# A change to a kernel

A Trainium2 kernel in raw Bass. Each change is traced through the code before it is run; then its result is given, and at the end why.

## The inputs

From the reference program:

~~~python
D_MODEL = 1024
BATCH = 1
SEQ = 256
DEPTH = 2
N_A_LAYERS = DEPTH // 2
N_B_LAYERS = DEPTH - N_A_LAYERS
PLE_DIM = 256
D_FF = 2816
EPS = 1e-6
N_SUBNORMS = 8
MLSTM_HEADS = 4
MLSTM_DV = D_MODEL // MLSTM_HEADS
MLSTM_DK = MLSTM_DV // 2
MLSTM_CHUNK = 128
MLSTM_QK_W = MLSTM_HEADS * MLSTM_DK
MLSTM_IN = 2 * MLSTM_QK_W + 2 * D_MODEL + 2 * MLSTM_HEADS
DIFF_HEAD_DIM = 64
DIFF_HEADS = D_MODEL // (2 * DIFF_HEAD_DIM)
Q_BLOCK = 128
DEPTH_2 = 1
D_CONV = D_MODEL
CONV_WIDTH = 3
N_HEADS = 16
HEAD_DIM = 64
D_ATTN = N_HEADS * HEAD_DIM
ATTN_PATTERNS = ((128, 1), (512, 4), (2048, 16))
QB = 128
IN_COLS = 4 * D_CONV + 4 * D_ATTN + 2 * D_MODEL
_drawn_inputs = setup_inputs
def setup_inputs(seed=0):
    out = dict(first_inputs(seed))
    for name, value in second_inputs(seed + 1).items():
        if name != "x":
            out[name + "_2"] = value
    return out
def setup_inputs(seed=0):
    import zlib
    import numpy as np
    out = dict(_drawn_inputs(seed))
    spreads = {}
    factors = {'norm_g_2': 8.0, 'b_merge_2': 42.401, 'final_g_2': 7.35, 'w_out_attn_2': 3.569}
    for name, (base, spread) in spreads.items():
        noise = np.random.default_rng([zlib.crc32(name.encode()), seed]).standard_normal(out[name].shape)
        drawn = base * np.exp(spread * noise) if base else spread * noise
        out[name] = jnp.asarray(drawn.astype(out[name].dtype))
    for name, factor in factors.items():
        out[name] = (out[name] * factor).astype(out[name].dtype)
    return out
~~~

## The kernel

This version passes the check below. Parts that the changes do not touch are left out, as marked.

~~~python
import math
from contextlib import ExitStack
import numpy as np
import concourse.bass as bass
from concourse import mybir
F32 = mybir.dt.float32
F32R = mybir.dt.float32r
BF16 = mybir.dt.bfloat16
I32 = mybir.dt.int32
ALU = mybir.AluOpType
ACT = mybir.ActivationFunctionType
AX = mybir.AxisListType.X
P = 128
# ... lines 14 to 26 left out
LOW_LAST = ("F0", "F1", "F2", "F3", "MI", "MO", "DQ", "DO", "P0", "P1", "KV")
# ... lines 28 to 35 left out
AH, AD = 16, 64
LCOLS = 3 * P
FFN_SLOTS = 3 * NIT
_N = dict(F0=FFN_SLOTS, MI=12, MO=4, F1=FFN_SLOTS, P0=5, KV=8, F2=FFN_SLOTS, DQ=4, DO=4,
          F3=FFN_SLOTS, P1=5, HI=40, HC=4, HA=4, HO=4)
S = {}
_at = 0
for _k, _v in _N.items():
    S[_k] = _at
    _at += _v
TOTAL = _at
T = {k: i for i, k in enumerate(("F0", "MI", "MO", "F1", "P0", "KV", "F2", "DQ", "DO", "F3", "P1",
                                 "HI", "HC", "HA", "HO"))}
PRE = dict(F0=0, MI=1, F1=2, P0=3, KV=4, F2=4, DQ=5, F3=6, P1=7, HI=8)
POST = dict(F0=0, MO=1, F1=2, P0=3, F2=4, DO=5, F3=6, P1=7)
FINAL_SUM = 17
FFN_NO = dict(F0=0, F1=1, F2=2, F3=3)
GAIN = dict(F0=0, MI=16, F1=32, P0=48, F2=64, DQ=80, F3=96, P1=112, KV=128, HI=136)
# ... lines 54 to 68 left out
def sum_no(j, t):
    if j == 2 * POST["F2"] + 1 and t:
# ... lines 71 to 85 left out
def psum_units(u):
    return u + 1 - 4 * sum(u >= 4 * T[q] for q in ("F2", "HC", "HA"))
def scaled_units(u):
    return psum_units(u) - 4 * sum(u >= 4 * T[q] for q in ("MO", "DO"))
def program(nc, A, out):
    ctx = ExitStack()
    with ctx:
        def sb(name, shape, dt=F32):
            return ctx.enter_context(nc.sbuf_tensor(name, shape, dt))
        def sem(name):
            return ctx.enter_context(nc.semaphore(name))
# ... lines 97 to 100 left out
        xT_hi, xT_lo = xT[:, :, 0, :], xT[:, :, 1, :]
# ... lines 102 to 122 left out
        rel = sb("rel", [P, LCOLS])
        times = sb("times", [P, LCOLS])
        ARENA = 13856
        arena = sb("arena", [P, ARENA])
        def area(at, *shape):
            n = int(np.prod(shape))
            assert at + n <= ARENA, (at, shape)
            v = arena[:, at:at + n]
# ... lines 131 to 146 left out
        xF = area(5632, 8, 256)
# ... lines 148 to 171 left out
        at = 1024
        m_g = area(at, TILES, 8)
        (m_e, m_l, m_lf, m_b, m_a, m_mx, m_negmx, m_last, m_lrow, m_exp0, m_exp1, m_den, m_rden, m_hssq, m_hmean,
         m_hz, m_prev, m_n, m_qn_den) = (area(at + 16 + 8 * i, 8 if i < 16 else 4) for i in range(19))
# ... lines 176 to 183 left out
        h_zT = area(10240, 8, 256)
        h_sc = area(12288, 2, LCOLS)
        h_pb = [area(13056, 6, P), tables]
        h_pT = hidden_T[:].rearrange("p f k c -> p (f k c)").bitcast(F32)[:, 0:4 * LCOLS].rearrange(
# ... lines 188 to 190 left out
        h_mx = area(13824, 2, 4)
        h_den = area(13832, 4, 2)
        h_rden = area(13840, 8, 2)
        h_o_blocks = [area(at, 1024) for at in (6144, 7168)]
        h_oT = area(4096, 8, 256)
# ... lines 196 to 206 left out
        h_blocks = {c: area(at, 1024) for c, at in ((0, 8192), (1, 9216), (2, 10240), (3, 11264), (7, 11264),
# ... lines 208 to 211 left out
        iota_i = arena[:, 8448:8448 + LCOLS].bitcast(I32)
        iand_i = arena[:, 8832:8832 + 2 * LCOLS].bitcast(I32)
        build = area(9600, 4, LCOLS)
# ... lines 215 to 217 left out
        gu = ctx.enter_context(nc.psum_tensor("gu", [P, TILES, 512], F32))
        tb = ctx.enter_context(nc.psum_tensor("tb", [P, 2, 512], F32))
# ... lines 220 to 232 left out
        t_lo_ready = sem("t_lo_ready")
# ... lines 234 to 255 left out
        gcol_in_psum = sem("gcol_in_psum")
        gcol_ready = sem("gcol_ready")
        p_landed = sem("p_landed")
        pt_in_psum = sem("pt_in_psum")
        pt_hi_ready = sem("pt_hi_ready")
        pt_lo_ready = sem("pt_lo_ready")
        gate_ready = sem("gate_ready")
        hb_ready = sem("hb_ready")
        out_ready = sem("out_ready")
        out_half_ready = sem("out_half_ready")
        out_landed = sem("out_landed")
        f_sums = sem("f_sums")
        f_root = sem("f_root")
        f_gained = sem("f_gained")
        kv_copied = sem("kv_copied")
        xf_copied = sem("xf_copied")
        xf_scaled = sem("xf_scaled")
        k_blocks_turned = sem("k_blocks_turned")
        k_bounced = sem("k_bounced")
        kt_landed = sem("kt_landed")
        def pair(c, t):
            return (gu[:, t, :], acc[:, t, 0:512], acc[:, t, 512:1024])[c % 3]
        def x_count(n, t, half):
# ... lines 279 to 284 stand in the diff
            if q in ("KV", "HI", "HA", "HO", "DO") or (q in ("P0", "P1", "DQ") and t):
                return acc[:, t, 512 * half:512 * half + 512]
            return tb[:, half, :]
        def scaled_bank(q, t, half):
            return tb[:, half, :] if q == "KV" and t else t_bank(q, t, half)
        D_STEPS = 12
        D_LAST = (1, 3, 7, 11)
        def d_step(i):
            return (0, (2 * i, 2 * i + 1)) if i < 4 else (1, (i - 4,))
        def d_maxima(i):
            return 4 * (i + 1) if i < 4 else 16 + 2 * (i - 3)
        d_small = gu[:, 1, :]
        def ht_count(f, n, t=0):
            return (NIT + 1) * f + n + 1 + t
        def turned_count(f, n, t=0):
            return 4 * f + (3 + t if n == NIT - 1 else min(n, 1) + 1)
        def row_count(f, n, per, i):
            return per * ((NIT - 3) * f + n - 2) + i + 1
        def gate_rows(j):
            return (gu[:, 0, :], tb[:, 1, :])[j]
        def up_rows(j):
            return (gu[:, 1, :], tb[:, 0, :])[j]
        def h_rows(n):
# ... lines 308 to 351 left out
        d_negmax = sem("d_negmax")
        d_exped = sem("d_exped")
        d_dif_ready = sem("d_dif_ready")
        d_dt_in_psum = sem("d_dt_in_psum")
        d_dt_ready = sem("d_dt_ready")
        d_o_in_psum = sem("d_o_in_psum")
        d_o_ready = sem("d_o_ready")
        d_y_ready = sem("d_y_ready")
        h_evac = sem("h_evac")
        h_unit_turned = sem("h_unit_turned")
        h_unit_stored = sem("h_unit_stored")
        h_unit_landed = sem("h_unit_landed")
        h_scores = sem("h_scores")
        h_negmax = sem("h_negmax")
        h_exped = sem("h_exped")
        h_p_ready = sem("h_p_ready")
        h_blocks_turned = sem("h_blocks_turned")
        h_bounced = sem("h_bounced")
        h_pt_landed = sem("h_pt_landed")
        h_pv_in_psum = sem("h_pv_in_psum")
        h_o_ready = sem("h_o_ready")
        h_silu = sem("h_silu")
# ... lines 374 to 379 stand in the diff
        h_bm_landed = sem("h_bm_landed")
        h_gpre = sem("h_gpre")
        h_sig = sem("h_sig")
        h_m_ready = sem("h_m_ready")
        f_gain_landed = sem("f_gain_landed")
        block = ctx.enter_context(nc.Block())
        @block.sync
        def _(sp):
            def small_loads():
                sp.dma_start(rows2[0:8], A["kv_norm"].rearrange("(k c) -> k c", c=P)).then_inc(rows2_landed, 16)
                sp.dma_start(rows2[8:16], A["norm_g_2"][0].rearrange("(k c) -> k c", c=P)
                             ).then_inc(rows2_landed, 16)
                sp.dma_start(rows2[16:40], A["conv_w_2"][0].rearrange("w (k c) -> (w k) c", c=P)
                             ).then_inc(rows2_landed, 16)
                sp.dma_start(p_nat, A["p"][0, 0].rearrange("(t p) c -> p t c", p=P)).then_inc(p_landed, 16)
                sp.dma_start(bg_bc[:], A["mlstm_b_gates"].broadcast_to([P, 8])).then_inc(wg_landed, 16)
                sp.dma_start(wg_raw[:], A["mlstm_w_in"][0].rearrange("(k p) c -> p k c", p=P)[:, :, 3072:3080]
                             ).then_inc(wg_landed, 16)
            def load(slot, halves):
                if slot.turn is None and slot.s == 1:
                    sp.wait_ge(x_landed[0], 16)
                    sp.dma_start(x[:, 1, :], A["x"][0, tok(1), :]).then_inc(x_landed[1], 16)
# ... lines 402 to 476 left out
            def load_o(half):
                sp.wait_ge(h_o_stored, 64 * (half + 1))
                sp.dma_start(h_oT[:, 4 * half:4 * half + 4].rearrange("p k (t a) -> p (k t) a", t=TILES),
# ... lines 480 to 519 left out
            ffn("F2", A["w_ffn_in"][1, 0], A["w_ffn_out"][1, 0], amid=store_keys)
# ... lines 521 to 526 left out
            linear(S["HC"], A["w_out_conv_2"][0], both, after=after_hc)
            linear(S["HA"], A["w_out_attn_2"][0], both)
# ... lines 529 to 536 left out
        def _(pool):
            pool.iota(iota_i[:, 0:P], pattern=[[-1, P]], base=256, channel_multiplier=1).then_inc(iota_ready, 1)
            pool.iota(iota_i[:, P:LCOLS], pattern=[[-1, 2 * P]], base=256 + P,
# ... lines 540 to 551 left out
            pool.affine_select(out=causal[:, P:LCOLS], in_=causal[:, P:LCOLS], compare_op=ALU.is_ge, fill=FAR,
# ... lines 553 to 577 left out
        def _(act):
            linked = [0]
            def link(ins):
                linked[0] += 1
                ins.then_inc(act_link, 1)
                act.wait_ge(act_link, linked[0])
            def round_hi(slot):
# ... lines 585 to 587 left out
                nc.scalar.copy(w_hi[:, slot.spl, :], w_raw[:, slot.raw, :]).then_inc(hi_ready, 1)
# ... lines 589 to 596 left out
                    act.wait_ge(sums_ready, sum_no(j, t))
                nc.scalar.activation(squares[:], src, ACT.Square,
                                     accum_out=ssq[:, 2 * j + t:2 * j + t + 1]).then_inc(sums_ready, 1)
            def pre_sum(name, t):
                m = PRE[name]
                if m == 0:
                    act.wait_ge(x_landed[t], 16)
                else:
                    act.wait_ge(x_ready, x_count(m - 1, t, 1))
                sum_of(2 * m, t, x[:, t, :])
            def keep_raw(t, half):
                nc.scalar.copy(xF[:, 4 * half:4 * half + 4, tok(t)],
                               t_bank("KV", t, half).rearrange("p (k c) -> p k c", k=4)).then_inc(xf_copied, 1)
            def t_hi(q, t, halves=(0, 1)):
                if q == "KV" and t == 0:
                    for half in halves:
                        act.wait_ge(t_in_psum, psum_units(4 * T[q] + 2 * t + half))
                        keep_raw(t, half)
                for half in halves:
                    u = 4 * T[q] + 2 * t + half
                    hi = xT_hi[:, 4 * half:4 * half + 4, tok(t)]
                    b = scaled_bank(q, t, half).rearrange("p (k c) -> p k c", k=4)
# ... lines 619 to 624 stand in the diff
                        act.wait_ge((tile0_used, slot_used)[t], S["F2"])
                        act.wait_ge(xf_scaled, half + 1)
                        nc.scalar.copy(hi, xF[:, 4 * half:4 * half + 4, tok(t)]).then_inc(t_hi_ready, 1)
                        continue
                    if q in GAIN:
                        act.wait_ge(t_scaled, scaled_units(u))
                        nc.scalar.copy(hi, b).then_inc(t_hi_ready, 1)
                        continue
                    act.wait_ge(t_in_psum, psum_units(u))
                    if q == "DO":
                        nc.scalar.activation(hi, b, ACT.Copy, scale=subln).then_inc(t_hi_ready, 1)
                    elif q in T_FACTOR:
                        nc.scalar.activation(hi, b, ACT.Copy, scale=T_FACTOR[q]).then_inc(t_hi_ready, 1)
                    else:
                        nc.scalar.copy(hi, b).then_inc(t_hi_ready, 1)
            def boundary(following, post_sum, between=lambda: None, late=lambda: None):
                post_sum(0)
                between()
                t_hi(following, 0)
                late()
                if following == "DQ":
                    pre_sum(following, 0)
# ... lines 647 to 664 left out
            def ffn(name, following):
# ... lines 666 to 669 left out
                def iteration(n, a, has_down):
                    b = a.plus(1)
                    def silu(t):
# ... lines 673 to 675 left out
                        else:
                            if name == "F2":
# ... lines 678 to 689 left out
                    if n < NIT - 1:
                        silu(1)
                        if n == 0 and name == "F0":
# ... lines 693 to 695 left out
                            nc.scalar.copy(wg_hi[:], wg_raw[:]).then_inc(wg_split, 1)
# ... lines 697 to 699 left out
                        nc.scalar.copy(hT_hi, tb[:, 0, :].rearrange("p (k c) -> p k c", k=2)
# ... lines 701 to 704 left out
                    def hidden_hi(t):
                        act.wait_ge(ht_in_psum, turned_count(f, n, t))
                        nc.scalar.copy((hT_hi, xT_hi)[t][:, 0:2, tok(t)],
# ... lines 708 to 716 left out
                def skewed_two():
# ... lines 718 to 725 left out
                    def turned(n):
                        act.wait_ge(ht_in_psum, turned_count(f, n))
                        nc.scalar.copy(hT_hi, tb[:, 0, :].rearrange("p (k c) -> p k c", k=2)
# ... lines 729 to 747 left out
                def by_rows(n, i, a):
# ... lines 749 to 755 left out
                    for j in range(2):
                        act.wait_ge(h_ready, i * 4 + (2 * NIT * f + 2 * n + j + 1))
                        nc.scalar.copy(h_rows(n)[0][:, j, :], up_rows(j)[:, 0:2 * P]).then_inc(row_hi_ready, 1)
# ... lines 759 to 762 left out
            def p_hi(layer):
                act.wait_ge(pt_in_psum, layer + 1)
                nc.scalar.copy(pT_hi, (acc[:, 1, 0:512], tb[:, 1, :])[layer].rearrange("p (k c) -> p k c", k=2)
# ... lines 766 to 791 left out
            def mlstm():
# ... lines 793 to 806 left out
                def turned_qk(i):
                    for w in (2 * i, 2 * i + 1):
                        act.wait_ge(m_pl_in_psum, w + 1)
                        dst = (m_qT, m_kT)[w // 2][:, :, tok(w % 2)]
                        nc.scalar.copy(dst, tb[:, w % 2, :].rearrange("p (h c) -> p h c", h=MH)
# ... lines 812 to 826 left out
                nc.scalar.copy(m_C.rearrange("p (a b) -> p a b", a=2), gu[:]).then_inc(m_state_ready, 1)
# ... lines 828 to 831 left out
                def turned_p(t):
                    act.wait_ge(m_pt_in_psum, t + 1)
                    nc.scalar.copy(m_PT[t], tb[:, t, :]).then_inc(m_pt_ready, 1)
# ... lines 835 to 860 left out
            def diff():
# ... lines 862 to 873 left out
                def exps(i):
                    t, hh = d_step(i)
                    act.wait_ge(d_negmax, d_maxima(i))
                    st = dstat[:, i % 2, :]
                    n, w = len(hh), P * (t + 1)
                    for a in range(2):
                        for k in range(n):
                            c = n * a + k
                            e = sc_[:, i % 2, 256 * a + w * k:256 * a + w * k + w]
                            ins = nc.scalar.activation(e, e, ACT.Exp, scale=-1.0, bias=st[:, c:c + 1],
                                                       accum_out=st[:, 4 + c:5 + c])
                    ins.then_inc(d_exped, 1)
                def turned(i):
# ... lines 887 to 889 left out
                    nc.scalar.copy(difT[:, i % 2, :], tb[:, 1, 0:256]).then_inc(d_dt_ready, 1)
# ... lines 891 to 950 left out
            def hybrid():
                m, s0 = PRE["HI"], S["HI"]
                def r(t):
                    return rstd[:, 2 * m + t:2 * m + t + 1]
                def store_heads(m):
                    act.wait_ge(h_blocks_turned, 2 * m + 2)
                    pieces = h_bounce[m % 2].rearrange("n (j b) (i a) -> b (n j) i a", j=4, i=4)
                    for i in range(4):
                        act.dma_start(pieces[:, :, i, :],
                                      h_pb[m % 2][32 * i:32 * i + 32].rearrange("b n (j a) -> b (n j) a", j=4)
                                      ).then_inc(h_bounced, 16)
                def load_heads(m):
                    if m >= 2:
                        act.wait_ge(h_pv_in_psum, 2 * m - 2)
                    if m:
                        act.wait_ge(h_pt_landed, 16 * m)
                    act.wait_ge(h_bounced, 64 * (m + 1))
                    act.dma_start(h_pT[:, m % 2], h_bounce[m % 2].rearrange("n p c -> p n c")).then_inc(h_pt_landed, 16)
                def step(k):
                    if k >= 4 and k % 2 == 0 and k // 2 - 2 < AH // 2:
                        load_heads(k // 2 - 2)
                    if k >= 3 and k % 2 == 1 and k // 2 - 1 < AH // 2:
                        store_heads(k // 2 - 1)
                    h = k
                    if h < AH:
# ... lines 976 to 982 stand in the diff
                steps = 0
                for c in range(20):
                    for j in range(2):
                        if 2 * c + j >= 2 and c < 18:
                            ahead(At(s0 + 2 * c + j))
                        if c >= 5 and steps < H_STEPS:
                            step(steps)
                            steps += 1
                    if c in (10, 12, 14, 15):
                        act.wait_ge(rstd_ready, 2 * m + 2)
                        for t in range(TILES):
                            act.wait_ge((tile0_used, slot_used)[t], s0 + 2 * c + 2)
                            act.wait_ge(h_unit_turned, H_S_FREE[c] + t)
                            nc.scalar.activation(h_s[:, H_PLACE[c], t, :], acc[:, t, 512 * (c % 2):512 * (c % 2) + 512],
                                                 ACT.Silu, scale=r(t)).then_inc(h_silu, 1)
                    if c == 15:
                        act.wait_ge(h_scores, AH)
                        act.dma_start(h_bm[0], A["b_merge_2"][:, 0:D].broadcast_to([P, D])).then_inc(h_bm_landed, 16)
                    if c == 17:
                        for cc in (16, 17):
                            for t in range(TILES):
                                g = h_gc[:, t, 512 * (cc % 2):512 * (cc % 2) + 512]
                                act.wait_ge(h_gpre, 2 * (cc - 16) + t + 1)
                                nc.scalar.activation(g, g, ACT.Sigmoid).then_inc(h_sig, 1)
                ahead(At(s0 + 36))
                ahead(At(s0 + 37))
                act.wait_ge(h_conv, 8)
                act.wait_ge(h_bm_landed, 16)
                act.dma_start(h_bm[1], A["b_merge_2"][:, D:2 * D].broadcast_to([P, D])).then_inc(h_bm_landed, 16)
# ... lines 1012 to 1018 stand in the diff
                        ahead(At(s0 + 38))
                        ahead(At(s0 + 39))
                    act.wait_ge(h_gpre, 4 + 2 * t + 2)
                    nc.scalar.activation(h_ga[:, t, :], h_ga[:, t, :], ACT.Sigmoid).then_inc(h_sig, 1)
                act.dma_start(f_gain, A["final_g_2"].rearrange("(o d) -> o d", o=1).broadcast_to([P, D])
                              ).then_inc(f_gain_landed, 16)
                ahead(At(S["HC"]))
                ahead(At(S["HC"] + 1))
                ahead(At(S["HC"] + 2))
                ahead(At(S["HC"] + 3))
                t_hi("HA", 0)
                for j in range(2):
                    ahead(At(S["HA"] + j))
                t_hi("HA", 1)
                for j in range(2, 4):
                    ahead(At(S["HA"] + j))
                t_hi("HO", 0)
                t_hi("HO", 1)
                for t in range(TILES):
                    for half in range(2):
                        cols = slice(512 * half, 512 * half + 512)
                        act.wait_ge(x_ready, x_count(8, t, half))
# ... lines 1041 to 1047 left out
            def first_hi(part):
                act.wait_ge(raw_landed[0], At(0).raw_count())
                cols = slice(512 * part, 512 * part + 512)
                nc.scalar.copy(w_hi[:, 0, cols], w_raw[:, 0, cols]
# ... lines 1052 to 1077 left out
            for half in range(2):
                act.wait_ge(t_scaled, scaled_units(4 * T["KV"] + 2 + half))
# ... lines 1080 to 1092 left out
            t_hi("F2", 0)
            ahead(At(S["KV"] + 7))
            t_hi("F2", 1)
            ahead(At(S["F2"]))
            ffn("F2", "DQ")
# ... lines 1098 to 1106 left out
        def _(dve):
            linked = [0]
            def link(ins):
                linked[0] += 1
                ins.then_inc(dve_link, 1)
                dve.wait_ge(dve_link, linked[0])
            v = nc.vector
            def rsqrt_steps(sums, mean, z, tmp, inv_n, root=None):
                link(v.tensor_scalar(mean, sums, inv_n, EPS, ALU.mult, ALU.add))
                link(v.tensor_scalar(z.bitcast(I32), mean.bitcast(I32), -0.5, MAGIC, ALU.mult, ALU.add))
# ... lines 1117 to 1119 left out
                        link(v.tensor_scalar(z, tmp, c, z, ALU.subtract, ALU.mult))
                    else:
                        link(v.tensor_tensor(tmp, z, mean, ALU.mult))
                        link(v.tensor_tensor(tmp, tmp, z, ALU.mult))
                        to = z if root is None or c < 768.0 else root
                        link(v.scalar_tensor_tensor(to, tmp, c, z, ALU.subtract, ALU.mult))
            def norm_steps(j, t):
                i = 2 * j + t
                dve.wait_ge(sums_ready, sum_no(j, t) + 1)
                rsqrt_steps(ssq[:, i:i + 1], meansq[:, i:i + 1], zed[:, i:i + 1], nt_[:, 0:1], 1.0 / D)
            def gain_of(q, half):
                g = GAIN[q] + 4 * half
                return gcol[:, g:g + 4].unsqueeze(2).broadcast_to([P, 4, P])
            def t_units(q, t, halves=(0, 1), amid=None):
                def scale(u):
                    dve.wait_ge(t_in_psum, psum_units(u))
                    if q == "KV" and t == 0:
                        dve.wait_ge(xf_copied, u % 2 + 1)
                    kc, to = (b.rearrange("p (k c) -> p k c", k=4)
                              for b in (t_bank(q, t, u % 2), scaled_bank(q, t, u % 2)))
                    v.tensor_tensor(to, kc, gain_of(q, u % 2), ALU.mult).then_inc(t_scaled, 1)
                def low(u):
# ... lines 1142 to 1149 stand in the diff
                    if q in T_FACTOR:
                        factor = subln if q == "DO" else T_FACTOR[q]
                        v.scalar_tensor_tensor(xT_lo[:, to[0], to[1]], b, factor, hi, ALU.mult, ALU.subtract
                                               ).then_inc(t_lo_ready, 1)
                    else:
                        v.tensor_tensor(xT_lo[:, to[0], to[1]], b, hi, ALU.subtract).then_inc(t_lo_ready, 1)
                for half in halves:
                    if q not in GAIN or q == "F2":
                        break
                    scale(4 * T[q] + 2 * t + half)
                if amid:
                    amid()
                for half in halves:
                    low(4 * T[q] + 2 * t + half)
            def pre_norm(name, t):
                m = PRE[name]
                norm_steps(2 * m, t)
                i = 4 * m + t
                v.tensor_scalar(rstd[:, 2 * m + t:2 * m + t + 1], zed[:, i:i + 1], ZS, None, ALU.mult
                                ).then_inc(rstd_ready, 1)
            def boundary(name, gain_no, weight, last_slot, following, before=None, between=None):
                n = POST[name]
                dve.wait_ge(gain_landed, 16 * gain_no)
                for t in range(TILES):
# ... lines 1174 to 1179 left out
                    for half in range(2):
# ... lines 1181 to 1187 left out
                        v.scalar_tensor_tensor(x[:, t, cols], y, weight * ZS, x[:, t, cols],
                                               ALU.mult, ALU.add).then_inc(x_ready, 1)
# ... lines 1190 to 1204 left out
            def ffn(name, gain_no, following):
# ... lines 1206 to 1209 left out
                def by_rows(n, i):
                    def step(k):
                        return i * 20 + row_count(f, n, 10, k)
                    def whole(rows, part, k):
# ... lines 1214 to 1217 left out
                        return v.tensor_tensor(high, high, part, ALU.add)
# ... lines 1219 to 1233 left out
                def iteration(n):
# ... lines 1235 to 1259 left out
                    def hidden_lo(t):
                        dve.wait_ge(ht_hi_ready, turned_count(f, n, t))
                        v.tensor_tensor((hT_lo, xT_lo)[t][:, 0:2, tok(t)],
# ... lines 1263 to 1311 left out
            def mlstm():
# ... lines 1313 to 1329 left out
                for t in range(TILES):
                    ins = v.scalar_tensor_tensor(m_g[:, t, :], tb[:, 1, 8 * t:8 * t + 8], r(t), bg_bc[:],
                                                 ALU.mult, ALU.add)
# ... lines 1333 to 1349 left out
                def causal_max(t):
                    dve.wait_ge(m_spread, t + 1)
                    v.tensor_tensor(m_am[:, t, :].rearrange("p (h c) -> p h c", h=MH),
                                    tb[:, 0, :].rearrange("p (h c) -> p h c", h=MH),
                                    causal[:, 0:P].unsqueeze(1).broadcast_to([P, MH, P]), ALU.add
# ... lines 1355 to 1371 left out
                link(v.tensor_tensor(m_prev, m_lrow[:, 0:4], m_lrow[:, 4:8], ALU.add))
# ... lines 1373 to 1385 left out
                def weigh(t):
# ... lines 1387 to 1389 left out
                    v.tensor_reduce(m_den[:, 4 * t:4 * t + 4], heads(m_am[:, t, :]), AX, ALU.add
# ... lines 1391 to 1402 left out
                link(v.tensor_tensor(m_den[:, 4:8], m_den[:, 4:8], m_qn_den, ALU.add))
# ... lines 1404 to 1408 left out
                def second_h():
                    dve.wait_ge(m_num_in_psum, 2)
                    for half in range(2):
                        ins = v.tensor_tensor(gu[:, half, :], acc[:, half, 0:512],
                                              m_h[:, 1, 512 * half:512 * half + 512], ALU.add)
# ... lines 1414 to 1423 left out
                for t in range(TILES):
                    c = slice(4 * t, 4 * t + 4)
                    if t:
                        dve.wait_ge(t_lo_ready, 4 * T["MO"] + 2)
# ... lines 1428 to 1443 left out
            def diff():
                def maxima(i):
# ... lines 1446 to 1450 left out
                    for a in range(2):
                        for k in range(n):
                            v.tensor_tensor_reduce(sc_[:, i % 2, 256 * a + w * k:256 * a + w * k + w],
                                                   (tb, gu)[a][:, 0, w * k:w * k + w], causal[:, P * t:P * t + w],
                                                   -1.0, 3.0e38, ALU.add, ALU.min,
                                                   dstat[:, i % 2, n * a + k:n * a + k + 1]).then_inc(d_negmax, 1)
                def difference(i):
                    t, hh = d_step(i)
                    n, w = len(hh), P * (t + 1)
                    st, r1 = dstat[:, i % 2, :], d_small[:, 80:80 + n]
                    dve.wait_ge(d_exped, i + 1)
                    v.reciprocal(hstat[:, 8 * t + hh[0]:8 * t + hh[0] + n], st[:, 4:4 + n])
                    link(v.reciprocal(r1, st[:, 4 + n:4 + 2 * n]))
                    link(v.scalar_tensor_tensor(st[:, 8:8 + n], r1, lamp[:, 5:6], st[:, 4:4 + n], ALU.mult, ALU.mult))
                    if i >= 2:
                        dve.wait_ge(d_dt_in_psum, i - 1)
                    for k in range(n):
                        ins = v.scalar_tensor_tensor(dif[:, i % 2, w * k:w * k + w],
                                                     sc_[:, i % 2, 256 + w * k:256 + w * k + w], st[:, 8 + k:9 + k],
                                                     sc_[:, i % 2, w * k:w * k + w], ALU.mult, ALU.add)
                    ins.then_inc(d_dif_ready, 1)
                def sums(g):
                    dve.wait_ge(d_o_ready, g + 1)
                    link(v.tensor_reduce(d_small[:, 4 * g:4 * g + 4],
                                         o_sq[:, g % 2, :].rearrange("p (h c) -> p h c", h=4), AX, ALU.add))
                def norms(g):
                    c = 4 * g
                    r0, z, zz = (hstat[:, at + c:at + c + 4] for at in (0, 16, 32))
                    sq, mean, tmp, root = (d_small[:, at + c:at + c + 4] for at in (0, 16, 32, 48))
# ... lines 1480 to 1490 left out
                def lam():
                    dve.wait_ge(d_lamexp, 1)
                    link(v.tensor_scalar(lamp[:, 5:6], lamp[:, 3:4], lamp[:, 2:3], -LAM0, ALU.subtract, ALU.add))
# ... lines 1494 to 1522 left out
                difference(9)
                t_units("DO", 0, (1,))
                maxima(11)
                difference(10)
                sums(2)
                difference(11)
                norms(2)
                normed(1, 0)
                sums(3)
                norms(3)
                normed(1, 1)
                t_units("DO", 1)
                boundary("DO", 7, 1.0, S["DO"] + 3, "F3")
            def hybrid():
                m, s0 = PRE["HI"], S["HI"]
                dve.wait_ge(rstd_ready, 2 * m + 2)
                def r(t):
                    return rstd[:, 2 * m + t:2 * m + t + 1]
                def bank(c, t):
                    return acc[:, t, 512 * (c % 2):512 * (c % 2) + 512]
                def step(k):
                    h = k
                    if h < AH:
# ... lines 1546 to 1552 stand in the diff
                        v.tensor_reduce(st[:, 3:4], s[:, P:LCOLS], AX, ALU.min).then_inc(h_negmax, 1)
# ... lines 1554 to 1563 stand in the diff
                            dve.wait_ge(h_bounced, 64 * (h // 2 - 1))
                        to = h_pb[(h // 2) % 2][:, 3 * (h % 2):3 * (h % 2) + 3, :].rearrange("p n (j a) -> p n j a", j=4)
                        v.transpose(to, s.rearrange("p (n j b) -> p n j b", n=3, j=4)).then_inc(h_blocks_turned, 1)
                    h = k - 5
                    if 0 <= h < AH:
                        dve.wait_ge(h_pv_in_psum, h + 1)
                        at = AD * (h % 2)
                        v.tensor_tensor(h_o[:, h // 2, :, at:at + AD],
                                        gu[:, h % 2, LCOLS:512].rearrange("p (t c) -> p t c", t=2),
                                        h_rden[:, h % 8, :].unsqueeze(2).broadcast_to([P, TILES, AD]), ALU.mult
                                        ).then_inc(h_o_ready, 1)
                def turn_unit(c):
                    if c in H_BLOCKS_FREE:
                        dve.wait_ge(h_unit_stored, 64 * (H_UNITS.index(H_BLOCKS_FREE[c]) + 1))
                    for t in range(TILES):
                        dve.wait_ge(h_evac, H_EVAC[c] - 1 + t)
                        if c < 4:
                            to = h_blocks[c].rearrange("p (k t j a) -> p t k j a", t=TILES, j=4, a=32)[:, t]
                        else:
                            to = h_blocks[c].rearrange("p (t j a k) -> p t k j a", t=TILES, j=4, a=32)[:, t]
                        v.transpose(to, h_s[:, H_PLACE[c], t, :].rearrange("p (k j b) -> p k j b", j=4, b=32)
                                    ).then_inc(h_unit_turned, 1)
                def take(c):
# ... lines 1587 to 1606 left out
                def convolve(k):
# ... lines 1608 to 1610 left out
                    z, u = h_zT[:, k, :], h_uT[:, k // 4, :, k % 4]
                    w = [gcol[:, CONVW + 8 * i + k:CONVW + 8 * i + k + 1] for i in range(3)]
                    link(v.tensor_scalar(z, u, w[2], None, ALU.mult))
                    link(v.scalar_tensor_tensor(z[:, 1:256], u[:, 0:255], w[1], z[:, 1:256], ALU.mult, ALU.add))
                    v.scalar_tensor_tensor(z[:, 2:256], u[:, 0:254], w[0], z[:, 2:256], ALU.mult, ALU.add
                                           ).then_inc(h_conv, 1)
                def gate_conv(c):
# ... lines 1618 to 1620 left out
                    z = h_zT[:, 4 * half:4 * half + 4, :]
                    v.tensor_tensor(z, h_turned[c].rearrange("p c k -> p k c"), z, ALU.mult).then_inc(h_z_ready, 2)
                def gate_before_sigmoid(c, t):
# ... lines 1624 to 1626 left out
                    v.scalar_tensor_tensor(g, bank(c, t), r(t), h_bm[c // 18][:, 512 * (c % 2):512 * (c % 2) + 512],
                                           ALU.mult, ALU.add).then_inc(h_gpre, 1)
                steps = 0
                for c in range(18):
# ... lines 1631 to 1634 left out
                        if (c, j) in H_CONVOLVE:
                            convolve(H_CONVOLVE[c, j])
                        if (c, j) in H_GATE_AT:
                            gate_conv(H_GATE_AT[c, j])
                    if c < 10 or c in (11, 13):
                        take(c)
                    elif c in (14, 15):
                        dve.wait_ge(h_o_ready, 8 * (c - 13))
                        for t in range(TILES):
                            dve.wait_ge(h_silu, H_SILU[c] - 1 + t)
                            o = h_o[:, 4 * (c - 14):4 * (c - 14) + 4, t, :]
                            v.tensor_tensor(o, o, h_s[:, H_PLACE[c], t, :].rearrange("p (k c) -> p k c", k=4),
                                            ALU.mult).then_inc(h_gated, 1)
                        for t in range(TILES):
                            dve.wait_ge(h_gated, 2 * (c - 14) + 2)
                            to = h_o_blocks[c - 14].rearrange("p (k t j a) -> p t k j a", k=4, t=TILES, j=4)[:, t]
                            v.transpose(to, h_o[:, 4 * (c - 14):4 * (c - 14) + 4, t, :].rearrange(
                                "p k (j b) -> p k j b", j=4)).then_inc(h_o_turned, 1)
                    elif c in (16, 17):
                        for t in range(TILES):
                            gate_before_sigmoid(c, t)
                for t in range(TILES):
# ... lines 1657 to 1665 stand in the diff
                for t in range(TILES):
                    dve.wait_ge((tile0_used, slot_used)[t], S["HC"] + 4)
                    for half, src in enumerate((gu, tb)):
                        cols = slice(512 * half, 512 * half + 512)
                        ins = v.tensor_tensor(h_m[:, t, cols], src[:, t, :], h_gc[:, t, cols], ALU.mult)
                    link(ins)
                    t_units("HA", t)
                for t in range(TILES):
                    dve.wait_ge(h_sig, 4 + t + 1)
                    dve.wait_ge((tile0_used, slot_used)[t], S["HA"] + 4)
                    link(v.tensor_tensor(h_ga[:, t, :], acc[:, t, :], h_ga[:, t, :], ALU.mult))
                    v.tensor_tensor(h_m[:, t, :], h_m[:, t, :], h_ga[:, t, :], ALU.add).then_inc(h_m_ready, 1)
                    t_units("HO", t)
                dve.wait_ge(f_gain_landed, 16)
                for t in range(TILES):
                    z, tmp, mean, part = (f_stat[:, 4 * t + i:4 * t + i + 1] for i in range(4))
                    for half, src in enumerate((gu, tb)):
                        cols = slice(512 * half, 512 * half + 512)
                        dve.wait_ge((tile0_used, slot_used)[t], S["HO"] + 2 * half + 2)
                        v.tensor_tensor(x[:, t, cols], src[:, t, :], x[:, t, cols], ALU.add
                                        ).then_inc(x_ready, 1)
                        dve.wait_ge(x_ready, x_count(8, t, half))
                        v.scalar_tensor_tensor(f_out[:, t, cols], x[:, t, cols], ZS, f_gain[:, cols],
                                               ALU.mult, ALU.mult).then_inc(f_gained, 1)
                        if half == 0:
                            dve.wait_ge(f_sums, 2 * t + 1)
                            link(v.tensor_scalar(part, f_ssq[:, 2 * t:2 * t + 1], 1.0 / D, EPS, ALU.mult, ALU.add))
                    dve.wait_ge(f_sums, 2 * t + 2)
                    link(v.tensor_scalar(mean, f_ssq[:, 2 * t + 1:2 * t + 2], 1.0 / D, part, ALU.mult, ALU.add))
                    link(v.tensor_scalar(z.bitcast(I32), mean.bitcast(I32), -0.5, MAGIC, ALU.mult, ALU.add))
# ... lines 1696 to 1704 left out
            def build_tables():
                dve.wait_ge(iota_ready, 2)
                fdist, m4, m16 = (build[:, i, :] for i in range(3))
                v.tensor_scalar(iand_i[:, 0:LCOLS], iota_i, 3, None, ALU.bitwise_and)
                v.tensor_scalar(iand_i[:, LCOLS:2 * LCOLS], iota_i, 15, None, ALU.bitwise_and)
                link(v.tensor_scalar(fdist, iota_i, -256.0, None, ALU.add))
                v.tensor_scalar(m4, iand_i[:, 0:LCOLS], 0.0, None, ALU.is_equal)
                link(v.tensor_scalar(m16, iand_i[:, LCOLS:2 * LCOLS], 0.0, None, ALU.is_equal))
                link(v.tensor_tensor(m4, m4, m16, ALU.add))
                link(v.scalar_tensor_tensor(m4, fdist, float(P), m4, ALU.is_le, ALU.add))
                link(v.scalar_tensor_tensor(times[:], fdist, 0.0, m4, ALU.is_ge, ALU.mult))
                link(v.tensor_scalar(m4, times[:], 0.5, FAR, ALU.is_le, ALU.mult))
# ... lines 1717 to 1752 left out
            for g, dst in enumerate((kn, v_sh)):
                if g:
# ... lines 1755 to 1761 left out
                    for half in range(2):
                        xk = xF[:, 4 * half:4 * half + 4, :]
                        g0 = GAIN["F2"] + 4 * half
                        v.tensor_tensor(xk, xk, gcol[:, g0:g0 + 4].unsqueeze(2).broadcast_to([P, 4, 256]), ALU.mult
                                        ).then_inc(xf_scaled, 1)
                for t in range(TILES):
# ... lines 1768 to 1772 left out
                    if g:
                        t_units("F2", t)
# ... lines 1775 to 1779 left out
            v.tensor_reduce(lamp[:, 0:2], lamv.rearrange("p (a d) -> p a d", a=2)[:, :, 0:64], AX, ALU.add
                            ).then_inc(d_lam, 1)
            ffn("F2", 6, "DQ")
# ... lines 1783 to 1787 left out
        def _(pe):
            mm = nc.tensor.matmul
            def has_t(q, t, half):
                pe.wait_ge(t_lo_ready, 4 * T[q] + 2 * t + half + 1)
            def has_t_hi(q, t, half):
                pe.wait_ge(t_hi_ready, 4 * T[q] + 2 * t + half + 1)
            def first_across_tile(s, out):
# ... lines 1795 to 1805 left out
                for k in range(4):
                    mm(out, xT_lo[:, 4 * s + k, tok(0)], hi(k)[0], start=False, stop=False)
# ... lines 1808 to 1815 left out
            def across_tile(slot, half, t, out, q=None):
# ... lines 1817 to 1822 left out
                def operands(k):
                    return (w_hi[:, slot.spl, 512 * k:512 * k + 512], w_lo[:, slot.spl, 512 * k:512 * k + 512],
                            xT_hi[:, 4 * half + k, tok(t)], xT_lo[:, 4 * half + k, tok(t)])
# ... lines 1826 to 1850 left out
            def down_tile(slot, a_hi, a_lo, t, first, final, amid=None, low=None):
                pe.wait_ge(lo_ready, slot.count())
                for k in range(2):
                    def w(ring, half):
                        return ring[:, slot.spl, D * k + 512 * half:D * k + 512 * half + 512]
                    st, sp_ = first and k == 0, final and k == 1
                    for half in range(2):
                        mm(acc[:, t, 512 * half:512 * half + 512], a_hi[:, k, tok(t)], w(w_hi, half),
                           start=st, stop=False)
# ... lines 1860 to 1870 left out
            def t_units(q, t, src, wait, halves=(0, 1)):
                for half in halves:
                    u = 4 * T[q] + 2 * t + half
                    wait(half)
                    if u >= 2:
                        pe.wait_ge(t_lo_ready, u - 1)
# ... lines 1877 to 1887 left out
            def ffn(name, following):
                f, s0 = FFN_NO[name], S[name]
                def gate_up_rows(n, i, a):
                    for half in range(2):
                        slot = a.plus(half)
                        pe.wait_ge(lo_ready, slot.count())
                        for part, pair_of in enumerate((gate_rows, up_rows)):
# ... lines 1895 to 1898 left out
                            def high(k, j):
                                at = 512 * k + 256 * part + P * j
                                return mm(pair_of(j), w_hi[:, slot.spl, at:at + P],
                                          xT[:, 4 * half + k, :, :].rearrange("p a c -> p (a c)"),
                                          start=(half == 0 and k == 0), stop=(half == 1 and k == 3))
                            def low(k, j):
                                at = 512 * k + 256 * part + P * j
                                return mm(pair_of(j)[:, 0:2 * P], w_lo[:, slot.spl, at:at + P],
# ... lines 1907 to 1937 left out
                def second_tile():
# ... lines 1939 to 1941 left out
                    elif name == "F2":
# ... lines 1943 to 2002 left out
                down_tile(a.plus(3), xT_hi, xT_lo, 1, False, True, amid=lambda: t_of_x(following, 0, (0,)),
# ... lines 2004 to 2015 left out
            def ple(name, layer, following):
                s0 = S[name]
                pe.wait_ge(pt_lo_ready, layer + 1)
                for t in range(TILES):
                    pe.wait_ge(x_ready, x_count(PRE[name] - 1, t, 1))
                    if t:
                        pe.wait_ge(t_lo_ready, 4 * T[name] + 4)
# ... lines 2023 to 2029 left out
            def mlstm():
# ... lines 2031 to 2042 left out
                for k in range(KT):
                    mm(o, wg_hi[:, k, :], xT_hi[:, k, :], start=(k == 0), stop=False)
                    mm(o, wg_lo[:, k, :], xT_hi[:, k, :], start=False, stop=False)
                    ins = mm(o, wg_hi[:, k, :], xT_lo[:, k, :], start=False, stop=(k == KT - 1))
# ... lines 2047 to 2135 left out
            def diff():
                s0 = S["DQ"]
                def half_slot(slot, half, part, t, out, q):
# ... lines 2139 to 2141 left out
                    for k in (2 * part, 2 * part + 1):
                        wh = w_hi[:, slot.spl, 512 * k:512 * k + 512]
                        wl = w_lo[:, slot.spl, 512 * k:512 * k + 512]
                        xh, xl = xT_hi[:, 4 * half + k, tok(t)], xT_lo[:, 4 * half + k, tok(t)]
# ... lines 2146 to 2279 left out
            def hybrid():
                s0 = S["HI"]
                def step(k):
                    h = k
                    if h < AH and h % 2 == 0:
# ... lines 2285 to 2290 left out
                        if h >= 6:
                            pe.wait_ge(h_o_ready, h - 5)
# ... lines 2293 to 2299 left out
                    if 0 <= h < AH:
                        pe.wait_ge(h_pt_landed, 16 * (h // 2 + 1))
                        if h + 4 < AH:
                            pe.wait_ge(h_negmax, h + 5)
                        if h >= 2:
                            pe.wait_ge(h_o_ready, h - 1)
                        o = gu[:, h % 2, LCOLS:512]
# ... lines 2307 to 2326 left out
                for t in range(TILES):
                    for i in range(4):
                        if i == 0:
                            pe.wait_ge(h_gpre, t + 1)
                        elif i == 2:
                            pe.wait_ge(h_gpre, 2 + t + 1)
# ... lines 2333 to 2337 left out
                pe.wait_ge(h_o_ready, AH)
                pe.wait_ge(h_z_ready, 4)
                by_tile(S["HC"], 4, "HC", gu_tb, (None, None))
                pe.wait_ge(h_gpre, 8)
                by_tile(S["HA"], 4, "HA", acc_outs, (None, lambda: t_of_m(0)))
# ... lines 2343 to 2374 left out
            ffn("F2", "DQ")
# ... lines 2376 to 2397 left out
~~~

## The check

Each version is built for the chip and then run in the instruction-level simulator with its race detector on. The run must end, and the outputs must be finite and agree with the reference within bounds. A version can fail by a data race, a semaphore race, a deadlock, NaN or inf, wrong values, a read of memory that it has not written, or a refusal by the build. The simulator fills memory that was never written with NaN and refuses most reads of bytes that still belong to an earlier tile. The race detector takes semaphore waits and drains, with what follows from them, as order. Queue order serves between TensorE's matmuls and transposes, except in the row-tile case below; on another engine it does not order a compute instruction's write after an earlier compute instruction's read, whatever the distance. It also counts as data races, when nothing orders them, two engines on one PSUM bank and 32-partition quadrant, reads included; two matmuls from different row tiles of one tiling mode into one bank and quadrant; and two Pool instructions in which different Q7 cores both read or both write the same 16 partitions, the cores being counted from each operand's start partition. A wait on an engine's compute instruction covers its earlier compute instructions. Most reads of SBUF or PSUM bytes last written under another tensor's name are refused, padding included.

## Change 1, to the kernel above

~~~diff
--- before.py
+++ after.py
@@ -279,6 +279,9 @@
             return 4 * n + 2 * t + half + 1
         def tok(t):
             return slice(t * P, (t + 1) * P)
+        h_s_psum = tb[:, :, 0:LCOLS]
+        def z_bank(half):
+            return (tb, gu)[half][:, 1, :]
         def t_bank(q, t, half):
             if q == "DO" and t:
                 return (tb, gu)[half][:, 1, :]
@@ -374,6 +377,8 @@
         h_conv = sem("h_conv")
         h_z_ready = sem("h_z_ready")
         h_gated = sem("h_gated")
+        h_z_in_psum = sem("h_z_in_psum")
+        h_ot_in_psum = sem("h_ot_in_psum")
         h_o_turned = sem("h_o_turned")
         h_o_stored = sem("h_o_stored")
         h_ot_landed = sem("h_ot_landed")
@@ -619,6 +624,8 @@
                     if q == "HA":
                         act.wait_ge((tile0_used, slot_used)[t], S["HA"])
                         act.wait_ge(h_ot_landed, 32)
+                        act.wait_ge(h_gpre, 4 + 2 * t + 2)
+                        nc.scalar.copy(b, h_oT[:, 4 * half:4 * half + 4, tok(t)]).then_inc(h_ot_in_psum, 1)
                         nc.scalar.copy(hi, h_oT[:, 4 * half:4 * half + 4, tok(t)]).then_inc(t_hi_ready, 1)
                         continue
                     if q == "F2":
@@ -976,7 +983,7 @@
                         act.wait_ge(h_negmax, h + 1)
                         at = 0
                         for t in range(TILES):
-                            e = h_sc[:, h % 2, at:at + P * (t + 1)]
+                            e = h_s_psum[:, h % 2, at:at + P * (t + 1)]
                             ins = nc.scalar.activation(e, e, ACT.Exp, scale=-1.0, bias=h_mx[:, h % 2, 2 + t:3 + t])
                             at += P * (t + 1)
                         ins.then_inc(h_exped, 1)
@@ -1012,7 +1019,12 @@
                 for t in range(TILES):
                     act.wait_ge((tile0_used, slot_used)[t], S["HC"])
                     act.wait_ge(h_z_ready, 4)
+                    act.wait_ge(h_o_ready, AH)
                     for half in range(2):
+                        if t:
+                            act.wait_ge(t_lo_ready, 4 * T["HC"] + half + 1)
+                        nc.scalar.copy(z_bank(half).rearrange("p (k c) -> p k c", k=4),
+                                       h_zT[:, 4 * half:4 * half + 4, tok(t)]).then_inc(h_z_in_psum, 1)
                         nc.scalar.copy(xT_hi[:, 4 * half:4 * half + 4, tok(t)],
                                        h_zT[:, 4 * half:4 * half + 4, tok(t)]).then_inc(t_hi_ready, 1)
                     if t == 0:
@@ -1142,8 +1154,10 @@
                     half = u % 2
                     dve.wait_ge(t_hi_ready, u + 1)
                     to = (slice(4 * half, 4 * half + 4), tok(t))
-                    if q in ("F2", "HA"):
-                        b = (xF if q == "F2" else h_oT)[:, 4 * half:4 * half + 4, tok(t)]
+                    if q == "HA":
+                        dve.wait_ge(h_ot_in_psum, 2 * t + half + 1)
+                    if q == "F2":
+                        b = xF[:, 4 * half:4 * half + 4, tok(t)]
                     else:
                         b = scaled_bank(q, t, half).rearrange("p (k c) -> p k c", k=4)
                     hi = xT_hi[:, to[0], to[1]].bitcast(F32)
@@ -1546,7 +1560,7 @@
                         dve.wait_ge(h_scores, h + 1)
                         if h >= 2:
                             dve.wait_ge(h_blocks_turned, h - 1)
-                        s, st = h_sc[:, h % 2, :], h_mx[:, h % 2, :]
+                        s, st = h_s_psum[:, h % 2, :], h_mx[:, h % 2, :]
                         link(v.scalar_tensor_tensor(s, rel[:], -(2.0 ** (-8.0 * (h + 1) / AH)),
                                                     gu[:, h % 2, 0:LCOLS], ALU.mult, ALU.subtract))
                         v.tensor_reduce(st[:, 2:3], s[:, 0:P], AX, ALU.min)
@@ -1554,10 +1568,10 @@
                     h = k - 1
                     if 0 <= h < AH:
                         dve.wait_ge(h_exped, h + 1)
-                        s = h_sc[:, h % 2, :]
-                        v.tensor_tensor_reduce(s[:, 0:P], s[:, 0:P], times[:, 0:P], 1.0, 0.0, ALU.mult, ALU.add,
+                        s, e = h_sc[:, h % 2, :], h_s_psum[:, h % 2, :]
+                        v.tensor_tensor_reduce(s[:, 0:P], e[:, 0:P], times[:, 0:P], 1.0, 0.0, ALU.mult, ALU.add,
                                                h_den[:, h % 4, 0:1])
-                        link(v.tensor_tensor_reduce(s[:, P:LCOLS], s[:, P:LCOLS], times[:, P:LCOLS], 1.0, 0.0,
+                        link(v.tensor_tensor_reduce(s[:, P:LCOLS], e[:, P:LCOLS], times[:, P:LCOLS], 1.0, 0.0,
                                                     ALU.mult, ALU.add, h_den[:, h % 4, 1:2]))
                         v.reciprocal(h_rden[:, h % 8, :], h_den[:, h % 4, :]).then_inc(h_p_ready, 1)
                         if h >= 4 and h % 2 == 0:
@@ -1657,9 +1671,10 @@
                     gate_before_sigmoid(18, t)
                     gate_before_sigmoid(19, t)
                     for half in range(2):
+                        dve.wait_ge(h_z_in_psum, 2 * t + half + 1)
                         dve.wait_ge(t_hi_ready, 4 * T["HC"] + 2 * t + half + 1)
                         at = (slice(4 * half, 4 * half + 4), tok(t))
-                        v.tensor_tensor(xT_lo[:, at[0], at[1]], h_zT[:, at[0], at[1]],
+                        v.tensor_tensor(xT_lo[:, at[0], at[1]], z_bank(half).rearrange("p (k c) -> p k c", k=4),
                                         xT_hi[:, at[0], at[1]].bitcast(F32), ALU.subtract).then_inc(t_lo_ready, 1)
                 dve.wait_ge(h_sig, 4)
                 dve.wait_ge(h_ot_landed, 32)
~~~

### Trace

1. The hunks in order.
 - New views: `h_s_psum = tb[:, :, 0:LCOLS]` (tb banks 0 and 1, 384 columns) and `z_bank(half)`, which is tb[1] for half 0 and gu[1] for half 1.
 - New semaphores `h_z_in_psum` and `h_ot_in_psum`.
 - `t_hi("HA")`: an h_gpre wait and a copy of h_oT into `b`, a bank of acc.
 - ScalarE Exp: works in tb instead of h_sc.
 - HC on ScalarE: an h_o_ready wait, a t_lo_ready wait for t=1, and a copy of h_zT into z_bank.
 - VectorE `low`: HA reads acc, not h_oT.
 - VectorE scores and minima in tb.
 - VectorE products read tb and write h_sc.
 - VectorE HC low part reads z_bank.

2. Operand rules. `scalar_tensor_tensor` takes rel (SBUF) and gu (PSUM) and writes tb in F32. The two `tensor_tensor_reduce` take tb and times. HC low takes z_bank and xT_hi. Each has one PSUM tensor input, and the Trainium skill's PSUM page allows VectorE at most one. Exp in place on fp32 PSUM and copies into fp32 PSUM by ScalarE are legal. A row of 384 fp32 is 1536 bytes, inside a 2 KiB bank.

3. Does the score pipeline collide in tb?
 - Trip 0: VectorE writes tb[0], a link waits, two minima follow, and h_negmax becomes 1. ScalarE waits for 1 and exps tb[0].
 - Trip 1: VectorE writes tb[1], another bank, then waits h_exped 1, reads tb[0] and writes h_sc[0].
 - Trip 2: tb[0] is overwritten. Head 0's Exp was awaited in trip 1, and head 0's two reads are covered by the `link` on the second product.
 - Trip 15 writes tb[1]; trip 16 waits h_exped 16 and consumes it. Closed on both banks.

4. Is h_sc safe with its new writer? Head h's product writes h_sc[h%2] in trip h+1. Head h-2's transpose read it, and trip h waited `h_blocks_turned, h - 1`, which covers that transpose. The transpose of `s` still reads h_sc, and both parts are written and linked first. Nothing stale.

5. Does anybody else use tb during the steps? HI transposes and outputs use acc (`t_bank` returns acc for HI, `bank(c, t)` is acc). Scores and PV lie in gu. Steps begin at c=5, after HI's operands were made. No competing access is printed.

6. HA staging. `t_bank("HA", t, half)` is acc[t, 512*half]. The last VectorE readers are `gate_before_sigmoid(18, t)` and `(19, t)`. Chunks 16 and 17 give h_gpre 4, then 2 per t, so `4 + 2 * t + 2` is 6 and 8: exact. `low` waits `h_ot_in_psum, 2 * t + half + 1`, giving 1, 2, 3, 4, and h_oT was awaited by ScalarE. HA's output goes to acc as well: column half 0 lands in acc[t, 0:512], the bank holding K half 0's copy, whose read posts the t_lo_ready that K half 0 needs. Column half 1 comes after K half 1. The pairing is sound.

7. HC staging, tile 0. ScalarE waits `h_o_ready, AH`, so gu[1] and tb[1] have been read for head 15. It writes tb[1] (half 0) and gu[1] (half 1). VectorE waits h_z_in_psum 1 and 2 and reads them. HC's tile 0 output is gu[0] and tb[0], read later as `src[:, t, :]` over `(gu, tb)`. Different banks.

8. Tile 1 on ScalarE waits `4 * T["HC"] + half + 1`, so tile 0's low part of that half has been read before its bank is overwritten. VectorE reaches those reads without anything of tile 1, so this wait makes no cycle. The h_z_in_psum counts 3 and 4 match.

9. Does HC's own output for tile 1 meet z? From `enumerate((gu, tb))` with `cols = slice(512 * half, ...)`, column half 0 of tile 1 lands in gu[1] and column half 1 in tb[1]. The HO wait `S["HO"] + 2 * half + 2` shows slots 0 and 1 making column half 0 in the same layout, and HC is loaded with the same `linear(..., both)`. Thus slot 0, K half 0, writes gu[1] first. But gu[1] is `z_bank(1)`, the copy of K half 1. The order is crossed relative to step 6.

10. What holds TensorE back there? `has_t` for (HC, 1, 0) waits t_lo_ready 4*T+3, posted by VectorE's read of tb[1]. ScalarE's write of z(1,1) into gu[1] and VectorE's read of it (which posts 4*T+4) come after that and have no edge to TensorE's slot 0. Weights may supply one: HC's rounding goes through `ahead`. The last calls are `ahead(At(S["HA"] + j))` up to HA+3 while HO must still be served, so `ahead` runs four slots forward. Then `ahead(At(s0 + 36))` prepares HC slot 0 before the z loop, and gives no order after z(1,1). TensorE's printed waits before HC are `h_o_ready, AH` and `h_z_ready, 4`; `h_gpre, 8` stands after HC. None reaches the gu[1] read.

11. The bodies of `by_tile` and `across_tile` are left out. A wait for both halves before slot 0 of tile 1 would close this, but no printed line shows one. HC is absent from LOW_LAST, which fits a per-half `has_t` at the head of the slot. Tile 0's four slots may give enough time in practice, but time is not order to the detector. The skill's PSUM page counts a TensorE write with another engine's access on one bank and quadrant as a collision.

12. Weighing. The score path, the HA path and the counts hold. The exposed access is HC tile 1, slot 0, writing gu[1] while z(1,1) is written and read there, with only K half 0's low part awaited. The forecast is a data race on gu[1], with the unseen body of `across_tile` as the remaining doubt.

Verdict before the run: it fails with a data race (chance of passing: 33 in 100).

### Result

The version failed with a data race.

~~~text
PsumBankConflict: PSUM bank conflict (core 0): PE WRITE(gu) and the earlier Activation WRITE(gu) both use PSUM bank 5, partitions 0-31, and nothing orders them: the earlier instruction is Activation instruction #686 and engine PE is only synchronized with Activation instructions through #685.
Prior Instruction I-2549 : ACT TensorCopy wait:S[t_lo_ready]>=50 out=[dt.float32@gu_set+512:[[1024, 128], [1, 512]]] in=[dt.float32@arena_set+11392:[[13856, 128], [256, 4], [1, 128]]]  update:S[h_z_in_psum]++1
Current Instruction I-10166 :  PE Matmult wait:S[t_lo_ready]>=51 out=[dt.float32@gu_set+512:[[1024, 128], [1, 512]]] in=[dt.float32r@w_hi_set+8192:[[12288, 128], [1, 512]], dt.float32r@xT_set+128:[[4096, 128], [1, 128]]] start_tensor_calc=True stop_tensor_calc=False tile_size=(128, 128) tile_position=(0, 0) 
~~~

## Trying a fix

Steps 9 and 10 found it: I-2549 copies z(1,1) into gu[1] after `t_lo_ready` 50, while HC's tile 1 matmul writes gu[1] after 51, awaiting K half 0 only. `z_bank` must pair K half 0 with gu[1]; swapping avoids another wait.

~~~diff
--- before.py
+++ after.py
@@ -282,5 +282,5 @@
         h_s_psum = tb[:, :, 0:LCOLS]
         def z_bank(half):
-            return (tb, gu)[half][:, 1, :]
+            return (gu, tb)[half][:, 1, :]
         def t_bank(q, t, half):
             if q == "DO" and t:
~~~

With the swap, `t_lo_ready` 51 follows the copy and the read of z(1,0) in gu[1], before TensorE writes there. Tile 1 reaches tb[1] only for column half 1, likely after K half 1's wait for 52. Tile 0's output stays in gu[0] and tb[0], and `h_o_ready, AH` still frees both staging banks. No count changes. The remaining risk is the HA staging in acc, which a later conflict could expose; its pairing looks sound. Chance of passing: 88 in 100.

The patched version passed the check.

The run confirms that pairing K half 0 with gu[1] cures the fault: the check passes with no wait or count added, and the patched version was not run on a chip. Nothing of the change is given up, and the printed lines show no other place to mend. That column half 1 of tile 1 comes after K half 1's wait rests on the left-out body of `by_tile`, as the forecast's "likely" says.

## Why change 1 failed

Two engines may use one PSUM bank and 32-partition quadrant only in an order that waits or drains supply, with what follows from them; the rule is in the check. Before the change VectorE's HC low part read `h_zT` in SBUF, so no copy of z lay in a bank that the product writes.

The Trainium skill's PSUM page says that colliding engines raise `PSUM_COLLISION` and give wrong data. Unordered, the copy could also land over the new sums. Whether the timing on a chip overlaps there was not run.

The trace in hindsight. The forecast was right, by the real cause. Steps 9 and 10 decide it, and their finding holds, though step 10 errs in two details that do not change it.

Step 10's list of TensorE's printed waits before HC is incomplete. It leaves out `h_gpre, t + 1` and `h_gpre, 2 + t + 1`, which go up to 4 and reach neither the copy of z(1,1) nor its read.

Step 10 also puts ScalarE's copy of z(1,1) after the post of `4 * T["HC"] + 3`, which is 51. That copy waits for 50 only and follows ScalarE's high part of K half 0; nothing orders it after 51. VectorE's read of z(1,1) does come after it.

Step 9 has HC's output banks from the printed `enumerate((gu, tb))` after the wait for `S["HC"] + 4`, but took the order of the slots by analogy with HO, whose load is left out. The message shows that the matmul with K half 0 of tile 1 does write gu[1]. Steps 10 and 11 rested on the left-out bodies of `by_tile` and `across_tile`. The failing run settles the doubt about the wait: the matmul that starts tile 1's product awaits K half 0's low part alone.

The patched version keeps the score and HA staging of steps 3 to 6, and both passed the check with it.

To carry over. When an operand is staged half by half in PSUM banks that the same product will write, check for each bank that the first matmul into it comes after the copy and the read of the half staged there. Where the second bank is written only after the wait for the other half's read, it is enough that the bank written first holds the half whose read the first matmul awaits, or that that matmul also awaits the other half's read.
